# A change to a kernel

A Trainium2 kernel in Tile for eight cores. Each change is traced through the code before it is run; then its result is given, and at the end why.

## The inputs

From the reference program:

~~~python
D_MODEL = 1024
BATCH = 1
SEQ = 512
DEPTH = 1
GRID_W = 64
CTX_LEN = 256
HEAD_DIM = 128
N_Q_HEADS = 4
N_KV_HEADS = 2
Q_PER_KV = N_Q_HEADS // N_KV_HEADS
ATTN_WIDTH = N_Q_HEADS * HEAD_DIM
KV_WIDTH = N_KV_HEADS * HEAD_DIM
AXIS_DIM = HEAD_DIM // 2
ROPE_THETA = 10000.0
Q_BLOCK = 128
CONV_WIDTH = D_MODEL - ATTN_WIDTH
CONV_K = 3
MIX_WIDTH = ATTN_WIDTH + CONV_WIDTH
Q_END = ATTN_WIDTH
K_END = Q_END + KV_WIDTH
KV_END = K_END + KV_WIDTH
CB_END = KV_END + CONV_WIDTH
CC_END = CB_END + CONV_WIDTH
IN_COLS = CC_END + CONV_WIDTH
N_EXPERTS = 32
TOP_K = 4
D_FF = D_MODEL
SWIGLU_LIMIT = 7.0
SWIGLU_ALPHA = 1.702
MOE_BLOCK = 128
N_MOD = 6
NORM_EPS = 1e-6
kernel_name = "hybrid_conv_gqa_moe_prefix_dit_block"
_first_inputs = setup_float32
_narrow_inputs = setup_float32
~~~

The reference program's inputs, by name, type and shape, before any split over the cores:

~~~text
x: bfloat16 [1, 512, 1024]
c: bfloat16 [1, 1024]
ctx: bfloat16 [1, 256, 1024]
c_ctx: bfloat16 [1024]
w_ada: bfloat16 [1, 1024, 6144]
b_ada: bfloat16 [1, 6144]
g_norm1: bfloat16 [1, 1024]
g_norm2: bfloat16 [1, 1024]
w_in: bfloat16 [1, 1024, 2560]
g_q: bfloat16 [1, 128]
g_k: bfloat16 [1, 128]
w_conv: bfloat16 [1, 3, 512]
w_out: bfloat16 [1, 1024, 1024]
w_router: bfloat16 [1, 1024, 32]
b_router: bfloat16 [1, 32]
w_gate_up: bfloat16 [1, 32, 1024, 2048]
b_gate_up: bfloat16 [1, 32, 2048]
w_down: bfloat16 [1, 32, 1024, 1024]
b_down: bfloat16 [1, 32, 1024]
g_final: bfloat16 [1024]
~~~

## The kernel

This version passes the check below.

~~~python
from contextlib import ExitStack
import ml_dtypes
import numpy as np
import concourse.bass as bass
from concourse import mybir
BF = mybir.dt.bfloat16
F32 = mybir.dt.float32
U32 = mybir.dt.uint32
AF = mybir.ActivationFunctionType
OP = mybir.AluOpType
AX = mybir.AxisListType
NCORE = 8
D = 1024
KC = 8
TOK = 64
CTX = 32
KEYS = TOK + CTX
ROWS = KEYS + 2
NE = 4
CAP = 128
EPS = 1e-6
GROUPS = [list(range(8))]
PENALTY = 4096.0
NW = 8
PACE = 2
def input_shard_spec():
    all8 = ("core_a", "core_b", "hbm")
    return {
        "c": (None, all8),
        "c_ctx": (all8,),
        "ctx": (None, all8, None),
        "w_ada": (None, all8, None),
        "w_gate_up": (None, all8, None, None),
        "b_gate_up": (None, all8, None),
        "w_down": (None, all8, None, None),
    }
def _rope_table():
    tab = np.zeros((NCORE, KEYS, 2, 128), np.float32)
    inv = (10000.0 ** (-np.arange(0, 64, 2, dtype=np.float32) / 64.0)).astype(np.float32)
    for r in range(NCORE):
        t = np.arange(TOK, dtype=np.float32)
        ang = np.stack([np.full((TOK, 1), r, np.float32) * inv, t[:, None] * inv], axis=1)
        c, s = np.cos(ang), np.sin(ang)
        cc = np.stack([c, c], axis=2).reshape(TOK, 128)
        ss = np.stack([-s, s], axis=2).reshape(TOK, 128)
        tab[r, :TOK, 0], tab[r, :TOK, 1] = cc, ss
        tab[r, TOK:, 0] = 1.0
    return tab
def _halo_table():
    m = np.ones((NCORE, 128, 2), np.float32)
    m[0, :, 0] = 0.0
    m[NCORE - 1, :, 1] = 0.0
    return m
def _consts_bf():
    ident = np.eye(128, dtype=np.float32)
    upper = np.triu(np.ones((128, 128), np.float32), 1)
    ones = np.ones((128, 128), np.float32)
    eq = np.zeros((128, 4, 64), np.float32)
    for rp in range(128):
        for q in range(4):
            eq[rp, q, q * 16 + rp % 16] = 1.0
    sel = np.zeros((128, 4, 128), np.float32)
    for e in range(4):
        sel[e, e] = 1.0
    return np.concatenate([ident, upper, ones, eq.reshape(128, 256), sel.reshape(128, 512)], axis=1).astype(ml_dtypes.bfloat16)
def _consts_f32():
    ident = np.eye(128, dtype=np.float32)
    iota = np.tile(np.arange(CAP, dtype=np.float32)[None] - PENALTY, (128, 1))
    e32 = np.tile(np.arange(32, dtype=np.float32)[None], (128, 1))
    return np.concatenate([ident, iota, e32], axis=1)
def kernel(tc, ins, outs):
    nc = tc.nc
    out = outs[0]
    PE, DVE, ACT, POOL, SP = (
        mybir.EngineType.PE,
        mybir.EngineType.DVE,
        mybir.EngineType.Activation,
        mybir.EngineType.Pool,
        mybir.EngineType.SP,
    )
    with ExitStack() as st:
        cp = st.enter_context(tc.sbuf_pool(name="cp", bufs=1))
        wp = st.enter_context(tc.sbuf_pool(name="wp", bufs=NW))
        pp = st.enter_context(tc.psum_pool(name="pp", bufs=1))
        def ct(shape, dt, name, tag=None, bufs=None):
            return cp.tile(shape, dt, name=name, tag=tag or name, bufs=bufs or 1)
        pt = mt = ct
        def ps(shape, dt, name):
            return pp.tile(shape, dt, name=name, tag="p1", bufs=8)
        mod1_all = ct([128, 8, 32], F32, "mod1_all")
        mod2_all = ct([128, 8, 32], F32, "mod2_all")
        kT_all = ct([128, 8, 2 * KEYS], BF, "kT_all")
        v_all = ct([KEYS, 8, 256], BF, "v_all")
        xn2_all = ct([128, 4, D], BF, "xn2_all")
        g_all = ct([128, 4, NE], BF, "g_all")
        recv = [ct([128, 4, 512], BF, f"recv{h}") for h in range(2)]
        fin_all = [ct([TOK, 8, 512], BF, f"fin_all{h}") for h in range(2)]
        shared = [mod1_all, mod2_all, kT_all, v_all, xn2_all, g_all, *recv, *fin_all]
        cc = st.enter_context(
            tc.collective(replica_groups=GROUPS, shared_outs=[t[:] for t in shared], sems=10)
        )
        st.enter_context(tc.manual_schedule(engines={PE, DVE, ACT, POOL, SP}))
        sem_i = iter(cc.sems)
        def exchange(dst, src, sizes=None, **kw):
            s = next(sem_i)
            inc = cc.remote_dma_broadcast_einops(dst, src, remote_sem=s, sizes=sizes, **kw)
            cc.wait_inc(s, inc, acquire=[dst])
        paced = []
        def behind(i, j):
            tc.add_manual_dep(
                i.ins,
                j.ins.name,
                mybir.DependencyInfo(mybir.DependencyClass.Sync, mybir.DependencyReason.DATA),
                reason="order of the DMA engines",
            )
        def wload(dst, src, eng=None, after=None):
            i = (eng or nc.sync).dma_start(out=dst, in_=src)
            if len(paced) >= PACE:
                behind(i, paced[-PACE])
            if after is not None:
                behind(i, after)
            paced.append(i)
        def wtile(name):
            return wp.tile([128, 8, 512], BF, name=name, tag="w")
        cbf_d = nc.inline_tensor(_consts_bf(), name="cbf")
        cf_d = nc.inline_tensor(_consts_f32(), name="cf32")
        rope_d = nc.inline_tensor(_rope_table(), name="rope")
        halo_d = nc.inline_tensor(_halo_table(), name="halo")
        c_sb = ct([128, 2], BF, "c_sb")
        nc.sync.dma_start(out=c_sb[:, 0:1], in_=ins["c"][0, :].rearrange("(p k) -> p k", p=128))
        nc.sync.dma_start(out=c_sb[:, 1:2], in_=ins["c_ctx"][:].rearrange("(p k) -> p k", p=128))
        cbf = ct([128, 1152], BF, "cbf_sb")
        wada1 = ct([128, 2048], BF, "wada1")
        wload(wada1[:], ins["w_ada"][0, :, 0:2048], nc.scalar)
        nc.scalar.dma_start(out=cbf[:], in_=cbf_d[:])
        nc.scalar.preload_act_table_set("exp_and_others")
        ident = cbf[:, 0:128]
        upper = cbf[:, 128:256]
        ones = cbf[:, 256:384]
        eqs = cbf[:, 384:640].rearrange("p (q t) -> p q t", q=4)
        sel = cbf[:, 640:1152].rearrange("p (e n) -> p e n", e=4)
        pid = nc.sync.partition_id()
        gpid = nc.gpsimd.partition_id()
        xs = ct([ROWS, D], BF, "xs")
        nc.sync.dma_start(out=xs[0:TOK, :], in_=ins["x"][0, bass.ds(pid * TOK, TOK), :])
        nc.sync.dma_start(out=xs[TOK:KEYS, :], in_=ins["ctx"][0, :, :])
        nc.sync.dma_start(out=xs[KEYS : KEYS + 1, :], in_=ins["x"][0, bass.ds((pid * TOK + 511) % 512, 1), :])
        nc.sync.dma_start(out=xs[KEYS + 1 : ROWS, :], in_=ins["x"][0, bass.ds((pid * TOK + TOK) % 512, 1), :])
        vrow = ct([76, 128], BF, "vrow")
        nc.gpsimd.dma_start(out=vrow[0:48, :], in_=ins["b_ada"][0, :].rearrange("(k p) -> k p", p=128))
        nc.gpsimd.dma_start(out=vrow[48:56, :], in_=ins["g_norm1"][0, :].rearrange("(k p) -> k p", p=128))
        nc.gpsimd.dma_start(out=vrow[56:64, :], in_=ins["g_norm2"][0, :].rearrange("(k p) -> k p", p=128))
        nc.gpsimd.dma_start(out=vrow[64:76, :], in_=ins["w_conv"][0].rearrange("j (b p) -> (j b) p", p=128))
        rope = ct([KEYS, 2, 128], F32, "rope_sb")
        nc.gpsimd.dma_start(out=rope[:], in_=rope_d[bass.ds(gpid, 1), :, :, :].rearrange("o t c f -> (o t) c f"))
        gqk = ct([KEYS, 2, 128], BF, "gqk")
        nc.gpsimd.dma_start(out=gqk[:, 0, :], in_=ins["g_q"][0:1, :].to_broadcast([KEYS, 128]))
        nc.gpsimd.dma_start(out=gqk[:, 1, :], in_=ins["g_k"][0:1, :].to_broadcast([KEYS, 128]))
        win = ins["w_in"][0].rearrange("(k p) n -> p k n", p=128)
        def load_in(lo, name, after=None):
            t = wtile(name)
            wload(t[:], win[:, :, lo : lo + 512], after=after)
            return t
        wkv = load_in(512, "wkv")
        mhalf = ct([128, 4], F32, "mhalf")
        nc.vector.memset(mhalf[:], -0.5)
        bdn = ct([32, D], BF, "bdn")
        def rsqrt_small(dst, src, rows, n):
            nc.gpsimd.tensor_scalar(dst, src, EPS, None, OP.add)
            nc.gpsimd.tensor_tensor(dst, dst, mhalf[0:rows, 0:n], OP.pow)
        th = pt([128, 2], F32, "th")
        nc.scalar.activation(th[:], c_sb[:], AF.Tanh, scale=0.5)
        chalf = pt([128, 2], F32, "chalf")
        nc.vector.tensor_scalar(chalf[:], c_sb[:], 0.5, None, OP.mult)
        sil = pt([128, 2], BF, "sil")
        nc.vector.scalar_tensor_tensor(sil[:], th[:], 1.0, chalf[:], OP.add, OP.mult)
        ps_m1 = ps([128, 32], F32, "ps_m1")
        for b in range(16):
            nc.tensor.matmul(ps_m1[:, 2 * b : 2 * b + 2], wada1[:, b * 128 : b * 128 + 128], sil[:], start=True, stop=True)
        mod1_own = pt([128, 32], F32, "mod1_own")
        made = nc.vector.tensor_copy(mod1_own[:], ps_m1[:])
        junk = pt([128, D], BF, "junk")
        ssx = pt([ROWS, 1], F32, "ssx")
        nc.scalar.activation(junk[0:ROWS, :], xs[:], AF.Square, scale=1.0 / 32, accum_out=ssx[:])
        rsx = pt([ROWS, 1], F32, "rsx")
        exchange(mod1_all[:], mod1_own[:], repeat="R p f -> S p R f")
        rsqrt_small(rsx[:], ssx[:], ROWS, 1)
        wq = load_in(0, "wq", made)
        wada2 = ct([128, 4096], BF, "wada2")
        wload(wada2[:], ins["w_ada"][0, :, 2048:6144])
        xnb = pt([ROWS, D], BF, "xnb")
        nc.vector.tensor_scalar(xnb[:], xs[:], rsx[:], None, OP.mult)
        ps_v = ps([128, 76], BF, "ps_v")
        nc.tensor.transpose(ps_v[:], vrow[:], ident[0:76, 0:76])
        vecT = pt([128, 76], F32, "vecT")
        nc.vector.tensor_copy(vecT[:], ps_v[:])
        g1T, g2T = vecT[:, 48:56], vecT[:, 56:64]
        ps_x = [ps([128, 8, 128], BF, f"ps_x{i}") for i in range(2)]
        for k in range(KC):
            nc.tensor.transpose(ps_x[0][:, k, 0:TOK], xnb[0:TOK, k * 128 : k * 128 + 128], ident[0:TOK, 0:TOK])
            nc.tensor.transpose(
                ps_x[1][:, k, TOK:ROWS], xnb[TOK:ROWS, k * 128 : k * 128 + 128], ident[TOK:ROWS, TOK:ROWS]
            )
        md1 = ct([128, 32], F32, "md1")
        nc.vector.tensor_reduce(md1[:], mod1_all[:].rearrange("p r f -> p f r"), AX.X, OP.add)
        mv = md1[:].rearrange("p (m v) -> p m v", v=2)
        nc.vector.tensor_tensor(mv, mv, vecT[:, 0:16].unsqueeze(2).to_broadcast([128, 16, 2]), OP.add)
        a1 = ct([128, 8, 2], F32, "a1")
        nc.vector.scalar_tensor_tensor(
            a1[:], mv[:, 8:16, :], 1.0, g1T.unsqueeze(2).to_broadcast([128, 8, 2]), OP.add, OP.mult
        )
        hT = pt([128, KC, KEYS], BF, "hT")
        hTc = pt([128, KC, TOK + 2], BF, "hTc")
        for k in range(KC):
            nc.vector.tensor_scalar(hT[:, k, 0:TOK], ps_x[0][:, k, 0:TOK], a1[:, k, 0:1], mv[:, k, 0:1], OP.mult, OP.add)
            nc.scalar.activation(
                hT[:, k, TOK:KEYS], ps_x[1][:, k, TOK:KEYS], AF.Identity, scale=a1[:, k, 1:2], bias=mv[:, k, 1:2]
            )
        vrow2 = ct([64, 128], BF, "vrow2")
        halo = ct([128, 2], F32, "halo_sb")
        cf = ct([128, 288], F32, "cf_sb")
        identf = cf[:, 0:128]
        iota_m = cf[:, 128:256]
        iota_e = cf[:, 256:288]
        wrt = ct([128, KC, 32], BF, "wrt")
        brt = ct([1, 32], BF, "brt")
        gfin = ct([TOK, D], BF, "gfin")
        tabs = {}
        for n, i in (("k", 1), ("q", 0)):
            cg = pt([KEYS, 128], F32, f"cg{n}")
            sg = pt([KEYS, 2, 2, 32], F32, f"sg{n}")
            nc.vector.tensor_tensor(cg[:], rope[:, 0, :], gqk[:, i, :], OP.mult)
            r4 = rope[:, 1, :].rearrange("t (a h f) -> t a h f", a=2, h=2)
            g4 = gqk[:, i, :].rearrange("t (a h f) -> t a h f", a=2, h=2)
            for h in range(2):
                nc.vector.tensor_tensor(sg[:, :, h, :], r4[:, :, h, :], g4[:, :, 1 - h, :], OP.mult)
            tabs[n] = (cg, sg)
        ps_k = ps([KEYS, 256], F32, "ps_k")
        ps_vv = ps([KEYS, 256], F32, "ps_vv")
        for k in range(KC):
            nc.tensor.matmul(ps_vv[:], hT[:, k, :], wkv[:, k, 256:512], start=k == 0, stop=k == 7)
        for k in range(KC):
            nc.tensor.matmul(ps_k[:], hT[:, k, :], wkv[:, k, 0:256], start=k == 0, stop=k == 7)
        v_own = pt([KEYS, 256], BF, "v_own")
        nc.scalar.copy(v_own[:], ps_vv[:])
        exchange(v_all[:], v_own[:], repeat="R t c -> S t R c")
        wcc = load_in(1536, "wcc")
        def norm_rope(src, nh, rows, tab, name):
            cg, sg = tab
            ss = pt([rows, nh], F32, f"ss{name}")
            for h in range(nh):
                nc.scalar.activation(
                    junk[0:rows, 0:128], src[:, h * 128 : h * 128 + 128], AF.Square, scale=128.0**-0.5, accum_out=ss[:, h : h + 1]
                )
            rs = pt([rows, nh], F32, f"rs{name}")
            rsqrt_small(rs[:], ss[:], rows, nh)
            mm = pt([rows, 2, nh, 128], F32, f"mm{name}", "x2" if nh == 4 else None)
            m1, m2 = mm[:, 0], mm[:, 1]
            s3 = src.rearrange("t (h f) -> t h f", h=nh)
            nc.vector.tensor_tensor(m1, s3, cg[0:rows, :].unsqueeze(1).to_broadcast([rows, nh, 128]), OP.mult)
            s5 = src.rearrange("t (n a h f) -> t n a h f", n=nh, a=2, h=2)
            m5 = m2.rearrange("t n (a h f) -> t n a h f", a=2, h=2)
            for h in range(2):
                nc.vector.tensor_tensor(
                    m5[:, :, :, h, :],
                    s5[:, :, :, 1 - h, :],
                    sg[0:rows, :, h, :].unsqueeze(1).to_broadcast([rows, nh, 2, 32]),
                    OP.mult,
                )
            nc.vector.tensor_tensor(m1, m1, m2, OP.add)
            ob = pt([rows, nh, 128], BF, f"ob{name}")
            nc.vector.tensor_tensor(ob[:], m1, rs[:].unsqueeze(2).to_broadcast([rows, nh, 128]), OP.mult)
            return ob
        kb = norm_rope(ps_k[:], 2, KEYS, tabs["k"], "k")
        for k in range(KC):
            nc.scalar.activation(
                hTc[:, k, 0 : TOK + 2 : TOK + 1], ps_x[1][:, k, KEYS:ROWS], AF.Identity, scale=a1[:, k, 0:1], bias=mv[:, k, 0:1]
            )
        nc.gpsimd.tensor_copy(hTc[:, :, 1 : TOK + 1], hT[:, :, 0:TOK])
        ps_q = ps([TOK, 512], F32, "ps_q")
        for k in range(KC):
            nc.tensor.matmul(ps_q[:], hT[:, k, 0:TOK], wq[:, k, :], start=k == 0, stop=k == 7)
        ps_kT = ps([128, 2, KEYS], BF, "ps_kT")
        for g in range(2):
            nc.tensor.transpose(ps_kT[:, g, :], kb[:, g, :], ident[0:KEYS, 0:KEYS])
        kT_own = pt([128, 2, KEYS], BF, "kT_own")
        nc.vector.tensor_copy(kT_own[:], ps_kT[:])
        exchange(kT_all[:], kT_own[:].rearrange("p g t -> p (g t)"), repeat="R p f -> S p R f")
        wcx = load_in(2048, "wcx")
        qb = norm_rope(ps_q[:], 4, TOK, tabs["q"], "q")
        ps_m2 = ps([128, 32], F32, "ps_m2")
        for b in range(32):
            nc.tensor.matmul(ps_m2[:, b : b + 1], wada2[:, b * 128 : b * 128 + 128], sil[:, 0:1], start=True, stop=True)
        mod2_own = pt([128, 32], F32, "mod2_own")
        nc.scalar.copy(mod2_own[:], ps_m2[:])
        exchange(mod2_all[:], mod2_own[:], repeat="R p f -> S p R f")
        wcb = load_in(1024, "wcb")
        wout = []
        for h in range(2):
            t = wtile(f"wout{h}")
            wload(t[:], ins["w_out"][0].rearrange("(k p) n -> p k n", p=128)[:, :, h * 512 : h * 512 + 512])
            wout.append(t)
        nc.gpsimd.dma_start(out=halo[:], in_=halo_d[bass.ds(gpid, 1), :, :].rearrange("o p c -> (o p) c"))
        nc.gpsimd.dma_start(out=wrt[:], in_=ins["w_router"][0].rearrange("(k p) n -> p k n", p=128))
        nc.gpsimd.dma_start(out=brt[:], in_=ins["b_router"][0:1, :])
        nc.gpsimd.dma_start(out=cf[:], in_=cf_d[:])
        nc.gpsimd.dma_start(out=vrow2[:], in_=ins["b_gate_up"][0].rearrange("e (b p) -> (e b) p", p=128))
        nc.gpsimd.dma_start(out=bdn[:], in_=ins["b_down"][0])
        nc.gpsimd.dma_start(
            out=gfin[:], in_=ins["g_final"][:].rearrange("(o n) -> o n", o=1).to_broadcast([TOK, D])
        )
        ps_qT = ps([128, 4, TOK], BF, "ps_qT")
        for h in range(4):
            nc.tensor.transpose(ps_qT[:, h, :], qb[:, h, :], ident[0:TOK, 0:TOK])
        qT = pt([128, 4, TOK], BF, "qT")
        nc.vector.tensor_copy(qT[:], ps_qT[:])
        ps_xr = ps([128, KC, TOK], BF, "ps_xr")
        for k in range(KC):
            nc.tensor.transpose(ps_xr[:, k, :], xs[0:TOK, k * 128 : k * 128 + 128], ident[0:TOK, 0:TOK])
        xT = pt([128, KC, TOK], BF, "xT")
        nc.scalar.copy(xT[:], ps_xr[:])
        mixT = pt([128, KC, TOK], BF, "mixT")
        HT = TOK + 2
        def conv_mm(w, name):
            p_ = ps([128, 4, HT], F32, name)
            for b in range(4):
                for k in range(KC):
                    nc.tensor.matmul(p_[:, b, :], w[:, k, b * 128 : b * 128 + 128], hTc[:, k, :], start=k == 0, stop=k == 7)
            return p_
        kT4 = kT_all[:].rearrange("p r (g t) -> p r g t", g=2)
        sc = 128.0**-0.5
        pTs = pt([KEYS, 2, 8, 128], BF, "pTs", "xg")
        def scores(g):
            p_ = [ps([128, 384], F32, f"ps_s{g}{i}") for i in range(2)]
            for i in range(2):
                nc.tensor.matmul(
                    p_[i][:],
                    qT[:, 2 * g : 2 * g + 2, :].rearrange("p h t -> p (h t)"),
                    kT4[:, 4 * i : 4 * i + 4, g, :],
                    start=True,
                    stop=True,
                )
            return p_
        def softmax(g, p_):
            m2_ = pt([128, 2], F32, f"mxx{g}")
            for i in range(2):
                nc.vector.tensor_reduce(m2_[:, i : i + 1], p_[i][:], AX.X, OP.max)
            mx = pt([128, 1], F32, f"mx{g}")
            nc.vector.tensor_scalar(mx[:], m2_[:, 0:1], m2_[:, 1:2], -sc, OP.max, OP.mult)
            f = pt([128, 768], BF, f"pf{g}")
            s2_ = pt([128, 2], F32, f"smm{g}")
            for i in range(2):
                nc.scalar.activation(
                    f[:, i * 384 : i * 384 + 384], p_[i][:], AF.Exp, scale=sc, bias=mx[:], accum_out=s2_[:, i : i + 1]
                )
            return f, s2_
        def attend(g, f, s_):
            inv = pt([128, 1], F32, f"inv{g}")
            nc.vector.tensor_tensor(inv[:], s_[:, 0:1], s_[:, 1:2], OP.add)
            nc.vector.reciprocal(inv[:], inv[:])
            nc.vector.tensor_scalar(f[:], f[:], inv[:], None, OP.mult)
            ps_pT = [ps([KEYS, 4, 128], BF, f"ps_pT{g}{i}") for i in range(2)]
            for r in range(8):
                nc.tensor.transpose(ps_pT[r // 4][:, r % 4, :], f[:, r * KEYS : r * KEYS + KEYS], ident)
            pT = pTs[:, g]
            nc.vector.tensor_copy(pT[:, 0:4, :], ps_pT[0][:])
            nc.scalar.copy(pT[:, 4:8, :], ps_pT[1][:])
            return pT
        def values(g, pT):
            ps_o = ps([128, 128], F32, f"ps_o{g}")
            for r in range(8):
                nc.tensor.matmul(ps_o[:], v_all[:, r, g * 128 : g * 128 + 128], pT[:, r, :], start=r == 0, stop=r == 7)
            nc.scalar.copy(mixT[:, 2 * g : 2 * g + 2, :].rearrange("p h t -> p (h t)"), ps_o[:])
        ps_s0 = scores(0)
        ps_s1 = scores(1)
        f0, s0 = softmax(0, ps_s0)
        f1, s1 = softmax(1, ps_s1)
        ps_cc = conv_mm(wcc, "ps_cc")
        ccs = pt([128, 4, HT], F32, "ccs")
        nc.scalar.copy(ccs[:], ps_cc[:])
        pT0 = attend(0, f0, s0)
        pT1 = attend(1, f1, s1)
        values(0, pT0)
        values(1, pT1)
        md2 = ct([128, 32], F32, "md2")
        nc.vector.tensor_reduce(md2[:], mod2_all[:].rearrange("p r f -> p f r"), AX.X, OP.add)
        nc.vector.tensor_tensor(md2[:], md2[:], vecT[:, 16:48], OP.add)
        gt1, sh2, sc2, gt2 = (md2[:, 8 * i : 8 * i + 8] for i in range(4))
        a2 = ct([128, 8], F32, "a2")
        nc.vector.scalar_tensor_tensor(a2[:], sc2, 1.0, g2T, OP.add, OP.mult)
        wr2 = ct([128, KC, 32], BF, "wr2")
        nc.vector.tensor_tensor(wr2[:], wrt[:], a2[:].unsqueeze(2).to_broadcast([128, KC, 32]), OP.mult)
        sh2b = pt([128, KC, TOK], BF, "sh2b")
        nc.vector.tensor_copy(sh2b[:], sh2.unsqueeze(2).to_broadcast([128, KC, TOK]))
        ps_cx = conv_mm(wcx, "ps_cx")
        u = pt([128, 4, HT], F32, "u")
        nc.vector.tensor_tensor(u[:], ps_cx[:], ccs[:], OP.mult)
        for i, col in ((0, 0), (1, HT - 1)):
            nc.vector.tensor_scalar(u[:, :, col], u[:, :, col], halo[:, i : i + 1], None, OP.mult)
        y3 = pt([128, 4, TOK], F32, "y3")
        for b in range(4):
            for j in range(3):
                wv = vecT[:, 64 + j * 4 + b : 65 + j * 4 + b]
                if j == 0:
                    nc.vector.tensor_scalar(y3[:, b, :], u[:, b, 0:TOK], wv, None, OP.mult)
                else:
                    nc.vector.scalar_tensor_tensor(y3[:, b, :], u[:, b, j : j + TOK], wv, y3[:, b, :], OP.mult, OP.add)
        ps_cb = conv_mm(wcb, "ps_cb")
        nc.vector.tensor_tensor(mixT[:, 4:8, :], ps_cb[:, :, 1 : TOK + 1], y3[:], OP.mult)
        ps_rb = ps([TOK, 32], F32, "ps_rb")
        nc.tensor.matmul(ps_rb[:], ones[0:1, 0:TOK], brt[:], start=True, stop=False)
        for k in range(KC):
            nc.tensor.matmul(ps_rb[:], sh2b[:, k, :], wrt[:, k, :], start=False, stop=k == 7)
        rb = pt([TOK, 32], F32, "rb")
        nc.vector.tensor_copy(rb[:], ps_rb[:])
        ps_b = ps([128, 64], BF, "ps_b")
        nc.tensor.transpose(ps_b[:], vrow2[:], ident[0:64, 0:64])
        bguT = ct([128, NE, 16], F32, "bguT")
        nc.vector.tensor_copy(bguT[:].rearrange("p e b -> p (e b)"), ps_b[:])
        x1T = ct([128, KC, TOK], F32, "x1T")
        x1b = pt([128, KC, TOK], BF, "x1b")
        sq2 = pt([128, KC, TOK], BF, "sq2")
        ps_n = [ps([TOK, 4, 128], BF, f"ps_n{i}") for i in range(2)]
        for hf in range(2):
            ps_w = ps([128, 4, TOK], F32, f"ps_w{hf}")
            for b in range(4):
                for j, k in enumerate((4, 5, 6, 7, 0, 1, 2, 3)):
                    nc.tensor.matmul(ps_w[:, b, :], wout[hf][:, k, b * 128 : b * 128 + 128], mixT[:, k, :], start=j == 0, stop=j == 7)
            sl = slice(hf * 4, hf * 4 + 4)
            for b in range(4):
                d = hf * 4 + b
                nc.vector.scalar_tensor_tensor(x1T[:, d, :], ps_w[:, b, :], gt1[:, d : d + 1], xT[:, d, :], OP.mult, OP.add)
            nc.scalar.copy(x1b[:, sl, :], x1T[:, sl, :])
            nc.scalar.activation(sq2[:, sl, :], x1T[:, sl, :], AF.Square, scale=1.0 / 32)
            for k in range(hf * 4, hf * 4 + 4):
                nc.tensor.transpose(ps_n[hf][:, k % 4, :], x1b[:, k, :], ident)
        ps_l = ps([TOK, 32], F32, "ps_l")
        ps_q2 = ps([TOK, 1], F32, "ps_q2")
        for k in range(KC):
            nc.tensor.matmul(ps_q2[:], sq2[:, k, :], ones[:, 0:1], start=k == 0, stop=k == 7)
        for k in range(KC):
            nc.tensor.matmul(ps_l[:], x1b[:, k, :], wr2[:, k, :], start=k == 0, stop=k == 7)
        rs2 = pt([TOK, 1], F32, "rs2")
        nc.vector.tensor_scalar(rs2[:], ps_q2[:], EPS, None, OP.add)
        nc.gpsimd.tensor_tensor(rs2[:], rs2[:], mhalf[0:TOK, 0:1], OP.pow)
        xn2 = pt([TOK, D], BF, "xn2", "xnb")
        xn2v = xn2[:].rearrange("t (k n) -> t k n", k=8)
        nc.vector.tensor_scalar(xn2v[:, 0:4, :], ps_n[0][:], rs2[:], None, OP.mult)
        nc.scalar.activation(xn2v[:, 4:8, :], ps_n[1][:], AF.Identity, scale=rs2[:])
        exchange(xn2_all[:], xn2[:], sizes=dict(q=4, p=16), repeat="R (q p) f -> S (R p) q f")
        lg = pt([TOK, 32], F32, "lg")
        nc.vector.scalar_tensor_tensor(lg[:], ps_l[:], rs2[:], rb[:], OP.mult, OP.add)
        m8 = pt([TOK, 8], F32, "m8")
        nc.vector.max(m8[:], lg[:])
        ix = pt([TOK, 8], U32, "ix")
        nc.vector.max_index(ix[:], m8[:], lg[:])
        nm = pt([TOK, 1], F32, "nm")
        nc.vector.tensor_scalar(nm[:], m8[:, 0:1], -1.0, None, OP.mult)
        ixf = pt([TOK, 4], F32, "ixf")
        nc.vector.tensor_copy(ixf[:], ix[:, 0:4])
        e4 = pt([TOK, 4], F32, "e4")
        es = pt([TOK, 1], F32, "es")
        nc.scalar.activation(e4[:], m8[:, 0:4], AF.Exp, bias=nm[:], accum_out=es[:])
        oh = pt([TOK, 4, 32], F32, "oh")
        nc.vector.tensor_tensor(
            oh[:],
            iota_e[0:TOK, :].unsqueeze(1).to_broadcast([TOK, 4, 32]),
            ixf[:].unsqueeze(2).to_broadcast([TOK, 4, 32]),
            OP.is_equal,
        )
        nc.vector.reciprocal(es[:], es[:])
        nc.vector.tensor_tensor(oh[:], oh[:], e4[:].unsqueeze(2).to_broadcast([TOK, 4, 32]), OP.mult)
        gs = pt([TOK, 32], F32, "gs")
        nc.vector.tensor_reduce(gs[:], oh[:].rearrange("t k e -> t e k"), AX.X, OP.add)
        gb = pt([TOK, 32], BF, "gb")
        gated = nc.vector.tensor_scalar(gb[:], gs[:], es[:], None, OP.mult)
        exchange(g_all[:], gb[:], sizes=dict(q=4, p=16), rearrange="R (q p) (S e) -> S (R p) q e")
        gt2b = ct([128, D], F32, "gt2b")
        hi = pt([128, 8], BF, "gt2hi")
        nc.vector.tensor_copy(hi[:], gt2)
        lo = pt([128, 8], F32, "gt2lo")
        nc.vector.tensor_tensor(lo[:], gt2, hi[:], OP.subtract)
        hilo = pt([128, 2, 8, 128], BF, "hilo", "xg")
        hib, lob = hilo[:, 0], hilo[:, 1]
        nc.vector.tensor_copy(hib, hi[:].unsqueeze(2).to_broadcast([128, 8, 128]))
        nc.vector.tensor_copy(lob, lo[:].unsqueeze(2).to_broadcast([128, 8, 128]))
        ps_g = [ps([128, 4, 128], F32, f"ps_g{i}") for i in range(2)]
        for k in range(KC):
            nc.tensor.matmul(ps_g[k // 4][:, k % 4, :], hib[:, k, :], ident, start=True, stop=False)
            nc.tensor.matmul(ps_g[k // 4][:, k % 4, :], lob[:, k, :], ident, start=False, stop=True)
        for i in range(2):
            nc.scalar.mul(gt2b[:, i * 512 : i * 512 + 512].rearrange("p (k n) -> p k n", k=4), ps_g[i][:], 0.5)
        x1 = ct([TOK, D], F32, "x1")
        for i in range(2):
            ps_x1 = ps([TOK, 4, 128], F32, f"ps_x1{i}")
            for k in range(4):
                nc.tensor.transpose(ps_x1[:, k, :], x1T[:, 4 * i + k, :], identf)
            nc.scalar.copy(x1[:, i * 512 : i * 512 + 512].rearrange("t (k n) -> t k n", k=4), ps_x1[:])
        ps_t = ps([32, TOK], BF, "ps_t")
        nc.tensor.transpose(ps_t[:], gb[:], ident[0:TOK, 0:TOK])
        gT = pt([32, TOK], BF, "gT")
        nc.scalar.copy(gT[:], ps_t[:])
        def add_down_bias():
            for i in range(2):
                sl = slice(i * 512, i * 512 + 512)
                p_ = ps([TOK, 512], F32, f"ps_bd{i}")
                nc.tensor.matmul(p_[:], gT[:], bdn[:, sl], start=True, stop=True)
                t_ = mt([TOK, 512], F32, f"bd{i}", "bd")
                nc.vector.scalar_tensor_tensor(t_[:], p_[:], 2.0, gt2b[0:TOK, sl], OP.mult, OP.mult)
                nc.vector.tensor_tensor(x1[:, sl], x1[:, sl], t_[:], OP.add)
        pm = ct([128, 4, NE], F32, "pm")
        mask = pt([128, 4 * NE], BF, "mask")
        nc.vector.tensor_scalar(mask[:], g_all[:].rearrange("p q e -> p (q e)"), 0.0, None, OP.is_gt)
        ps_p = ps([128, 4 * NE], F32, "ps_p")
        for q in range(4):
            sl = slice(q * NE, q * NE + NE)
            nc.tensor.matmul(ps_p[:, sl], upper, mask[:, sl], start=True, stop=q == 0)
            for j in range(q):
                nc.tensor.matmul(ps_p[:, sl], ones, mask[:, j * NE : j * NE + NE], start=False, stop=j == q - 1)
        nc.vector.scalar_tensor_tensor(
            pm[:].rearrange("p q e -> p (q e)"), mask[:], -PENALTY, ps_p[:], OP.mult, OP.add
        )
        y = mt([128, NE, D], BF, "y", "wada2")
        C = mt([128, NE, 4, 128], BF, "C", "wada1")
        S, SG, xe, act = {}, {}, {}, {}
        def make_S(e):
            S[e] = mt([128, 4, 128], BF, f"S{e}", "S", 2)
            nc.vector.tensor_tensor(
                S[e][:],
                pm[:, :, e].unsqueeze(2).to_broadcast([128, 4, 128]),
                iota_m.unsqueeze(1).to_broadcast([128, 4, 128]),
                OP.is_equal,
            )
            SG[e] = mt([128, 4, 128], BF, f"SG{e}", "SG", 2)
            nc.vector.tensor_tensor(SG[e][:], S[e][:], g_all[:, :, e].unsqueeze(2).to_broadcast([128, 4, 128]), OP.mult)
        def dispatch(e):
            p_ = [ps([128, 4, 128], F32, f"ps_xe{e}{i}") for i in range(2)]
            xe[e] = mt([128, KC, 128], BF, f"xe{e}", "xe", 2)
            for k in range(KC):
                for q in range(4):
                    nc.tensor.matmul(p_[k // 4][:, k % 4, :], xn2_all[:, q, k * 128 : k * 128 + 128], S[e][:, q, :], start=q == 0, stop=q == 3)
            for k in range(KC):
                if k < 4:
                    nc.vector.tensor_scalar(xe[e][:, k, :], p_[k // 4][:, k % 4, :], a2[:, k : k + 1], sh2[:, k : k + 1], OP.mult, OP.add)
                else:
                    nc.scalar.activation(
                        xe[e][:, k, :], p_[k // 4][:, k % 4, :], AF.Identity, scale=a2[:, k : k + 1], bias=sh2[:, k : k + 1]
                    )
            ps_c = ps([128, 4, 128], BF, f"ps_c{e}")
            for q in range(4):
                nc.tensor.transpose(ps_c[:, q, :], SG[e][:, q, :], ident)
            nc.scalar.copy(C[:, e, :, :], ps_c[:])
        def load_gu(e, h, g):
            w = wtile(f"gu{e}{h}{g}")
            after = gated if (e, h, g) == (0, 1, 0) else None
            lo = g * 1024 + h * 512
            wload(w[:], ins["w_gate_up"][0, e].rearrange("(k p) n -> p k n", p=128)[:, :, lo : lo + 512], after=after)
            return w
        def load_dn(e, half):
            w = wtile(f"dn{e}{half}")
            wload(w[:], ins["w_down"][0, e].rearrange("(k p) n -> p k n", p=128)[:, :, half * 512 : half * 512 + 512])
            return w
        def gate_up(e, h):
            p_ = [ps([128, 4, 128], F32, f"ps_gu{e}{h}{g}") for g in range(2)]
            w = [load_gu(e, h, 0), load_gu(e, h, 1)]
            for g in range(2):
                for b in range(4):
                    for k in range(KC):
                        nc.tensor.matmul(p_[g][:, b, :], w[g][:, k, b * 128 : b * 128 + 128], xe[e][:, k, :], start=k == 0, stop=k == 7)
            gh = mt([128, 4, 128], F32, f"gh{e}{h}", "gh", 2)
            ln = mt([128, 4, 128], F32, f"ln{e}{h}", "ln", 1)
            tt = mt([128, 4, 128], F32, f"tt{e}{h}", "tt", 1)
            for b in range(4):
                nc.vector.tensor_scalar(gh[:, b, :], p_[0][:, b, :], bguT[:, e, h * 4 + b : h * 4 + b + 1], 7.0, OP.add, OP.min)
            nc.scalar.activation(tt[:], gh[:], AF.Tanh, scale=0.851)
            for b in range(4):
                nc.scalar.activation(ln[:, b, :], p_[1][:, b, :], AF.Identity, bias=bguT[:, e, 8 + h * 4 + b : 9 + h * 4 + b])
            nc.vector.scalar_tensor_tensor(gh[:], tt[:], 1.0, gh[:], OP.add, OP.mult)
            nc.vector.tensor_scalar(ln[:], ln[:], 7.0, -7.0, OP.min, OP.max)
            nc.vector.scalar_tensor_tensor(act[e][:, h * 4 : h * 4 + 4, :], ln[:], 1.0, gh[:], OP.add, OP.mult)
        def down(e, half, dst):
            sl = slice(half * 512, half * 512 + 512)
            wd = load_dn(e, half)
            for k in range(KC):
                nc.tensor.matmul(dst, act[e][:, k, :], wd[:, k, :], start=k == 0, stop=k == 7)
            nc.vector.tensor_tensor(y[:, e, sl], dst, gt2b[:, sl], OP.mult)
        make_S(0)
        dispatch(0)
        for e in range(NE):
            act[e] = mt([128, KC, 128], BF, f"act{e}", "act", 2)
            gate_up(e, 0)
            if e == 1:
                add_down_bias()
            if e + 1 < NE:
                make_S(e + 1)
            gate_up(e, 1)
            if e + 1 < NE:
                dispatch(e + 1)
                for half in range(2):
                    ps_y = ps([128, 512], F32, f"ps_y{e}{half}")
                    down(e, half, ps_y[:])
        x2 = mt([TOK, 2, 512], F32, "x2")
        xg = mt([TOK, 2, 512], F32, "xg")
        ssf = mt([TOK, 2], F32, "ssf")
        comb = [mt([128, 4, 512], BF, f"comb{h}") for h in range(2)]
        for half in range(2):
            sl = slice(half * 512, half * 512 + 512)
            pc = [ps([128, 512], F32, f"ps_cmb{half}{q}") for q in range(4)]
            for q in range(4):
                for e in range(NE - 1):
                    nc.tensor.matmul(pc[q][:], C[:, e, q, :], y[:, e, sl], start=e == 0, stop=False)
            ps_y = ps([128, 512], F32, f"ps_y3{half}")
            down(NE - 1, half, ps_y[:])
            for q in range(4):
                nc.tensor.matmul(pc[q][:], C[:, NE - 1, q, :], y[:, NE - 1, sl], start=False, stop=True)
            for q in range(4):
                if q % 2 == 0:
                    nc.vector.tensor_copy(comb[half][:, q, :], pc[q][:])
                else:
                    nc.scalar.copy(comb[half][:, q, :], pc[q][:])
            exchange(recv[half][:], comb[half][:], sizes=dict(q=4, p=16), rearrange="R (S p) q f -> S (R p) q f")
        for half in range(2):
            sl = slice(half * 512, half * 512 + 512)
            ps_r = ps([TOK, 512], F32, f"ps_r{half}")
            for q in range(4):
                nc.tensor.matmul(ps_r[:], eqs[:, q, :], recv[half][:, q, :], start=q == 0, stop=q == 3)
            nc.vector.tensor_tensor(x2[:, half, :], ps_r[:], x1[:, sl], OP.add)
            nc.scalar.activation(junk[0:TOK, 0:512], x2[:, half, :], AF.Square, scale=1.0 / 32, accum_out=ssf[:, half : half + 1])
            nc.vector.tensor_tensor(xg[:, half, :], x2[:, half, :], gfin[:, sl], OP.mult)
        rf = mt([TOK, 1], F32, "rf")
        nc.vector.scalar_tensor_tensor(rf[:], ssf[:, 0:1], EPS, ssf[:, 1:2], OP.add, OP.add)
        nc.gpsimd.tensor_tensor(rf[:], rf[:], mhalf[0:TOK, 0:1], OP.pow)
        fin = [mt([TOK, 512], BF, f"fin{h}") for h in range(2)]
        nc.vector.tensor_scalar(fin[0][:], xg[:, 0, :], rf[:], None, OP.mult)
        nc.scalar.activation(fin[1][:], xg[:, 1, :], AF.Copy, scale=rf[:])
        for half in range(2):
            exchange(fin_all[half][:], fin[half][:], repeat="R t f -> S t R f")
        for half in range(2):
            nc.sync.dma_start(
                out=out[0].rearrange("(r t) f -> t r f", r=8)[:, :, half * 512 : half * 512 + 512], in_=fin_all[half][:]
            )
~~~

## The check

Each version is built for the chip and then run in the instruction-level simulator with its race detector on. The run must end, and the outputs must be finite and agree with the reference within bounds. A version can fail by a data race, a semaphore race, a deadlock, NaN or inf, wrong values, a read of memory that it has not written, or a refusal by the build. The simulator fills memory that was never written with NaN and refuses most reads of bytes that still belong to an earlier tile. Tile gives a tile its slot at its first write; tiles of one tag take their slots in the order in which the code first writes them, while other ready work may be reordered; a deadlock over slots is found when the kernel is built.

## Change 1, to the kernel above

~~~diff
--- before.py
+++ after.py
@@ -284,9 +284,9 @@
         for g in range(2):
             nc.tensor.transpose(ps_kT[:, g, :], kb[:, g, :], ident[0:KEYS, 0:KEYS])
         kT_own = pt([128, 2, KEYS], BF, "kT_own")
-        nc.vector.tensor_copy(kT_own[:], ps_kT[:])
+        made = nc.vector.tensor_copy(kT_own[:], ps_kT[:])
         exchange(kT_all[:], kT_own[:].rearrange("p g t -> p (g t)"), repeat="R p f -> S p R f")
-        wcx = load_in(2048, "wcx")
+        wcx = load_in(2048, "wcx", made)
         qb = norm_rope(ps_q[:], 4, TOK, tabs["q"], "q")
         ps_m2 = ps([128, 32], F32, "ps_m2")
         for b in range(32):
@@ -371,17 +371,30 @@
             for r in range(8):
                 nc.tensor.matmul(ps_o[:], v_all[:, r, g * 128 : g * 128 + 128], pT[:, r, :], start=r == 0, stop=r == 7)
             nc.scalar.copy(mixT[:, 2 * g : 2 * g + 2, :].rearrange("p h t -> p (h t)"), ps_o[:])
+        ps_cc = conv_mm(wcc, "ps_cc")
+        ccs = pt([128, 4, HT], F32, "ccs")
+        nc.scalar.copy(ccs[:], ps_cc[:])
         ps_s0 = scores(0)
         ps_s1 = scores(1)
         f0, s0 = softmax(0, ps_s0)
         f1, s1 = softmax(1, ps_s1)
-        ps_cc = conv_mm(wcc, "ps_cc")
-        ccs = pt([128, 4, HT], F32, "ccs")
-        nc.scalar.copy(ccs[:], ps_cc[:])
         pT0 = attend(0, f0, s0)
         pT1 = attend(1, f1, s1)
         values(0, pT0)
         values(1, pT1)
+        ps_cx = conv_mm(wcx, "ps_cx")
+        u = pt([128, 4, HT], F32, "u")
+        nc.vector.tensor_tensor(u[:], ps_cx[:], ccs[:], OP.mult)
+        for i, col in ((0, 0), (1, HT - 1)):
+            nc.vector.tensor_scalar(u[:, :, col], u[:, :, col], halo[:, i : i + 1], None, OP.mult)
+        yt = [pt([128, 4, TOK], F32, f"y3{j}") for j in range(3)]
+        for j in range(3):
+            wv = vecT[:, 64 + 4 * j : 68 + 4 * j].unsqueeze(2).to_broadcast([128, 4, TOK])
+            nc.vector.tensor_tensor(yt[j][:], u[:, :, j : j + TOK], wv, OP.mult)
+        nc.vector.tensor_tensor(yt[0][:], yt[0][:], yt[1][:], OP.add)
+        nc.vector.tensor_tensor(yt[0][:], yt[0][:], yt[2][:], OP.add)
+        ps_cb = conv_mm(wcb, "ps_cb")
+        nc.vector.tensor_tensor(mixT[:, 4:8, :], ps_cb[:, :, 1 : TOK + 1], yt[0][:], OP.mult)
         md2 = ct([128, 32], F32, "md2")
         nc.vector.tensor_reduce(md2[:], mod2_all[:].rearrange("p r f -> p f r"), AX.X, OP.add)
         nc.vector.tensor_tensor(md2[:], md2[:], vecT[:, 16:48], OP.add)
@@ -392,21 +405,6 @@
         nc.vector.tensor_tensor(wr2[:], wrt[:], a2[:].unsqueeze(2).to_broadcast([128, KC, 32]), OP.mult)
         sh2b = pt([128, KC, TOK], BF, "sh2b")
         nc.vector.tensor_copy(sh2b[:], sh2.unsqueeze(2).to_broadcast([128, KC, TOK]))
-        ps_cx = conv_mm(wcx, "ps_cx")
-        u = pt([128, 4, HT], F32, "u")
-        nc.vector.tensor_tensor(u[:], ps_cx[:], ccs[:], OP.mult)
-        for i, col in ((0, 0), (1, HT - 1)):
-            nc.vector.tensor_scalar(u[:, :, col], u[:, :, col], halo[:, i : i + 1], None, OP.mult)
-        y3 = pt([128, 4, TOK], F32, "y3")
-        for b in range(4):
-            for j in range(3):
-                wv = vecT[:, 64 + j * 4 + b : 65 + j * 4 + b]
-                if j == 0:
-                    nc.vector.tensor_scalar(y3[:, b, :], u[:, b, 0:TOK], wv, None, OP.mult)
-                else:
-                    nc.vector.scalar_tensor_tensor(y3[:, b, :], u[:, b, j : j + TOK], wv, y3[:, b, :], OP.mult, OP.add)
-        ps_cb = conv_mm(wcb, "ps_cb")
-        nc.vector.tensor_tensor(mixT[:, 4:8, :], ps_cb[:, :, 1 : TOK + 1], y3[:], OP.mult)
         ps_rb = ps([TOK, 32], F32, "ps_rb")
         nc.tensor.matmul(ps_rb[:], ones[0:1, 0:TOK], brt[:], start=True, stop=False)
         for k in range(KC):
@@ -417,6 +415,21 @@
         nc.tensor.transpose(ps_b[:], vrow2[:], ident[0:64, 0:64])
         bguT = ct([128, NE, 16], F32, "bguT")
         nc.vector.tensor_copy(bguT[:].rearrange("p e b -> p (e b)"), ps_b[:])
+        gt2b = ct([128, D], F32, "gt2b")
+        hi = pt([128, 8], BF, "gt2hi")
+        nc.vector.tensor_copy(hi[:], gt2)
+        lo = pt([128, 8], F32, "gt2lo")
+        nc.vector.tensor_tensor(lo[:], gt2, hi[:], OP.subtract)
+        hilo = pt([128, 2, 8, 128], BF, "hilo", "xg")
+        hib, lob = hilo[:, 0], hilo[:, 1]
+        nc.vector.tensor_copy(hib, hi[:].unsqueeze(2).to_broadcast([128, 8, 128]))
+        nc.vector.tensor_copy(lob, lo[:].unsqueeze(2).to_broadcast([128, 8, 128]))
+        ps_g = [ps([128, 4, 128], F32, f"ps_g{i}") for i in range(2)]
+        for k in range(KC):
+            nc.tensor.matmul(ps_g[k // 4][:, k % 4, :], hib[:, k, :], ident, start=True, stop=False)
+            nc.tensor.matmul(ps_g[k // 4][:, k % 4, :], lob[:, k, :], ident, start=False, stop=True)
+        for i in range(2):
+            nc.scalar.mul(gt2b[:, i * 512 : i * 512 + 512].rearrange("p (k n) -> p k n", k=4), ps_g[i][:], 0.5)
         x1T = ct([128, KC, TOK], F32, "x1T")
         x1b = pt([128, KC, TOK], BF, "x1b")
         sq2 = pt([128, KC, TOK], BF, "sq2")
@@ -432,8 +445,8 @@
                 nc.vector.scalar_tensor_tensor(x1T[:, d, :], ps_w[:, b, :], gt1[:, d : d + 1], xT[:, d, :], OP.mult, OP.add)
             nc.scalar.copy(x1b[:, sl, :], x1T[:, sl, :])
             nc.scalar.activation(sq2[:, sl, :], x1T[:, sl, :], AF.Square, scale=1.0 / 32)
-            for k in range(hf * 4, hf * 4 + 4):
-                nc.tensor.transpose(ps_n[hf][:, k % 4, :], x1b[:, k, :], ident)
+        for k in range(KC):
+            nc.tensor.transpose(ps_n[k // 4][:, k % 4, :], x1b[:, k, :], ident)
         ps_l = ps([TOK, 32], F32, "ps_l")
         ps_q2 = ps([TOK, 1], F32, "ps_q2")
         for k in range(KC):
@@ -475,39 +488,6 @@
         gb = pt([TOK, 32], BF, "gb")
         gated = nc.vector.tensor_scalar(gb[:], gs[:], es[:], None, OP.mult)
         exchange(g_all[:], gb[:], sizes=dict(q=4, p=16), rearrange="R (q p) (S e) -> S (R p) q e")
-        gt2b = ct([128, D], F32, "gt2b")
-        hi = pt([128, 8], BF, "gt2hi")
-        nc.vector.tensor_copy(hi[:], gt2)
-        lo = pt([128, 8], F32, "gt2lo")
-        nc.vector.tensor_tensor(lo[:], gt2, hi[:], OP.subtract)
-        hilo = pt([128, 2, 8, 128], BF, "hilo", "xg")
-        hib, lob = hilo[:, 0], hilo[:, 1]
-        nc.vector.tensor_copy(hib, hi[:].unsqueeze(2).to_broadcast([128, 8, 128]))
-        nc.vector.tensor_copy(lob, lo[:].unsqueeze(2).to_broadcast([128, 8, 128]))
-        ps_g = [ps([128, 4, 128], F32, f"ps_g{i}") for i in range(2)]
-        for k in range(KC):
-            nc.tensor.matmul(ps_g[k // 4][:, k % 4, :], hib[:, k, :], ident, start=True, stop=False)
-            nc.tensor.matmul(ps_g[k // 4][:, k % 4, :], lob[:, k, :], ident, start=False, stop=True)
-        for i in range(2):
-            nc.scalar.mul(gt2b[:, i * 512 : i * 512 + 512].rearrange("p (k n) -> p k n", k=4), ps_g[i][:], 0.5)
-        x1 = ct([TOK, D], F32, "x1")
-        for i in range(2):
-            ps_x1 = ps([TOK, 4, 128], F32, f"ps_x1{i}")
-            for k in range(4):
-                nc.tensor.transpose(ps_x1[:, k, :], x1T[:, 4 * i + k, :], identf)
-            nc.scalar.copy(x1[:, i * 512 : i * 512 + 512].rearrange("t (k n) -> t k n", k=4), ps_x1[:])
-        ps_t = ps([32, TOK], BF, "ps_t")
-        nc.tensor.transpose(ps_t[:], gb[:], ident[0:TOK, 0:TOK])
-        gT = pt([32, TOK], BF, "gT")
-        nc.scalar.copy(gT[:], ps_t[:])
-        def add_down_bias():
-            for i in range(2):
-                sl = slice(i * 512, i * 512 + 512)
-                p_ = ps([TOK, 512], F32, f"ps_bd{i}")
-                nc.tensor.matmul(p_[:], gT[:], bdn[:, sl], start=True, stop=True)
-                t_ = mt([TOK, 512], F32, f"bd{i}", "bd")
-                nc.vector.scalar_tensor_tensor(t_[:], p_[:], 2.0, gt2b[0:TOK, sl], OP.mult, OP.mult)
-                nc.vector.tensor_tensor(x1[:, sl], x1[:, sl], t_[:], OP.add)
         pm = ct([128, 4, NE], F32, "pm")
         mask = pt([128, 4 * NE], BF, "mask")
         nc.vector.tensor_scalar(mask[:], g_all[:].rearrange("p q e -> p (q e)"), 0.0, None, OP.is_gt)
@@ -584,8 +564,26 @@
             for k in range(KC):
                 nc.tensor.matmul(dst, act[e][:, k, :], wd[:, k, :], start=k == 0, stop=k == 7)
             nc.vector.tensor_tensor(y[:, e, sl], dst, gt2b[:, sl], OP.mult)
+        def add_down_bias():
+            for i in range(2):
+                sl = slice(i * 512, i * 512 + 512)
+                p_ = ps([TOK, 512], F32, f"ps_bd{i}")
+                nc.tensor.matmul(p_[:], gT[:], bdn[:, sl], start=True, stop=True)
+                t_ = mt([TOK, 512], F32, f"bd{i}", "bd")
+                nc.vector.scalar_tensor_tensor(t_[:], p_[:], 2.0, gt2b[0:TOK, sl], OP.mult, OP.mult)
+                nc.vector.tensor_tensor(x1[:, sl], x1[:, sl], t_[:], OP.add)
         make_S(0)
         dispatch(0)
+        x1 = ct([TOK, D], F32, "x1")
+        for i in range(2):
+            ps_x1 = ps([TOK, 4, 128], F32, f"ps_x1{i}")
+            for k in range(4):
+                nc.tensor.transpose(ps_x1[:, k, :], x1T[:, 4 * i + k, :], identf)
+            nc.scalar.copy(x1[:, i * 512 : i * 512 + 512].rearrange("t (k n) -> t k n", k=4), ps_x1[:])
+        ps_t = ps([32, TOK], BF, "ps_t")
+        nc.tensor.transpose(ps_t[:], gb[:], ident[0:TOK, 0:TOK])
+        gT = pt([32, TOK], BF, "gT")
+        nc.scalar.copy(gT[:], ps_t[:])
         for e in range(NE):
             act[e] = mt([128, KC, 128], BF, f"act{e}", "act", 2)
             gate_up(e, 0)
~~~

### Trace

Step 1. The hunks in order.
- kT hunk: `made` is rebound to the copy into `kT_own`, and the load of `wcx` gains `after=made`. Tag "w" on the SP queue.
- Attention hunk: `conv_mm(wcc)` and `ccs` move before the scores. `ps_cx`, `u`, the halo multiply and `ps_cb` move before `md2`. The tile `y3` becomes three tiles `yt[0..2]`, named y30, y31 and y32, in pool `cp`.
- The old conv block after `sh2b` is removed.
- `gt2b`, `hi`, `lo`, `hilo` (tag "xg") and `ps_g0/1` move ahead of `x1T`.
- The `ps_n` transposes move out of the `hf` loop.
- The old `gt2b`, `x1`, `ps_t`, `gT` and `add_down_bias` texts are removed. `add_down_bias` is redefined after `down`, and `x1`, `ps_t` and `gT` follow `dispatch(0)`.

Step 2. Can the wait of `wcx` on `made` close a cycle? The copy needs `ps_kT`. Its transposes follow the `ps_q` matmuls on PE, which need `wq`, and they read `kb`, which needs `ps_k` and `wkv`. Both loads, and `wcc`, precede `wcx` in SP order. `exchange(kT_all...)` is also written before `wcx`. `wq = load_in(0, "wq", made)` ran with the earlier `made`, so the rebinding does not touch it. `paced[-PACE]` still names an earlier load. No cycle.

Step 3. Weight slots: wkv, wq, wcc, wcx, wcb, wout0, wout1 and gu000 take eight. gu001 is the ninth and needs the slot of wkv, last read by the `ps_k` matmuls far earlier. The order of first writes in tag "w" is unchanged.

Step 4. Does the vectorised convolution compute the same taps? The old scalar was column `64 + j * 4 + b`. The new slice `vecT[:, 64 + 4 * j : 68 + 4 * j]` gives 64..67 for j=0, 68..71 for j=1 and 72..75 for j=2, with b as the second axis. `unsqueeze(2).to_broadcast([128, 4, TOK])` matches `u[:, :, j : j + TOK]`, which for j=2 ends at 66 = HT. The sum yt0+yt1+yt2 has the old order of addition. All operands are SBUF tensors from partition 0, so no quadrant mismatch arises. In the last multiply only `ps_cb` is in PSUM, which respects the one-PSUM-input rule that the Trainium skill states in its PSUM page. Values agree.

Step 5. Who writes the inputs of the moved conv? `hTc` has its ACT halo columns and the POOL copy, both before `ps_q`. `ccs` is written before `u`. `halo` is loaded on the gpsimd queue, written above `ps_qT`. `wcb` is loaded above that too. Every reader follows its writer in the text, and Tile adds the semaphores.

Step 6. PSUM slots, eight of tag "p1". Around attention the order is ps_xr, ps_cc, s00, s01, s10, s11, pT00, pT01, pT10, pT11, o0, o1, cx, cb, rb, b, g0, g1, w0, w1, n0, n1. At s11 at most six tiles are live: xr and cc are freed by ACT copies that stand before the Exp calls on ACT, and the four scores are freed by max on DVE and Exp on ACT. pT00 and pT01 find room, and pT10 may reuse s00. No freeing instruction stands behind the write that needs its bank.

Step 7. The norm section: w0 is released by DVE after four multiply-adds, w1 likewise. n0 and n1 stay live until `xn2`, with q2 and l beside them: four live, room for more. `ps_n[k // 4][:, k % 4, :]` selects the same places as before. Then p, xe00, xe01, c0, x10, x11 and t are each drained by DVE or ACT before the next need. This closes without a cycle.

Step 8. Tag "xg" has one buffer: pTs, hilo, xg. `hilo` is first written after `values(1, pT1)`, the last reader of `pTs`, and its last readers are the `ps_g` matmuls. `xg` comes at the end. `gt2` comes from `md2`, which now precedes the block. `identf` is not used until `ps_x1`.

Step 9. `add_down_bias` reads `x1`, `gT` and `gt2b` when called at e == 1. `x1` and `gT` are bound and written just after `dispatch(0)`, so the name and the bytes exist. `gated` is still bound before `load_gu`. `x1T` is a tile of its own and is intact at the late transposes.

Step 10. Space: three tiles of 4*64*4 = 1024 bytes replace one, a growth of 2048. How much was free? Per partition, padded to 32 bytes, for the passing code:
- Shared: 1024+1024+3072+4096+8192+32+8192+16384 = 42016.
- c_sb 32, cbf 2304, wada1/C 4096, xs 2048, vrow 256, rope 1024, gqk 512, mhalf 32, bdn 2048, th/chalf/sil 96, mod1_own 128, junk 2048, ssx/rsx 64, wada2/y 8192, xnb/xn2 2048: 24928, running 66944.
- vecT 320, md1 128, a1 64, hT 1536, hTc 1056, vrow2 256, halo 32, cf 1152, wrt 512, brt 64, gfin 2048, cg/sg 2048: 9216, running 76160.
- v_own 512, ssk/rsk 64, mmk 2048, obk 512, kT_own 384, ssq/rsq 64, tag x2 4096, obq 1024, mod2_own 128, qT 512, xT 1024, mixT 1024: 11392, running 87552.
- tag xg 4096, pf 3072, softmax columns 256, ccs 1056, md2 128, a2 32, wr2 512, sh2b 1024, u 1056, y3 1024: 12256, running 99808.
- rb 128, bguT 256, x1T 2048, x1b 1024, sq2 1024: 4480. Router tiles rs2, m8, ix, nm, ixf, e4, es 224, lg 128, oh 512, gs 128, gb 64: 1056. Running 105344.
- gt2b 4096, hi/lo 64, x1 4096, gT 128, bd 2048, pm 64, mask 32: 10528, running 115872.
- S 2048, SG 2048, xe 4096, act 4096, gh 4096, ln 2048, tt 2048: 20480, running 136352.
- ssf 32, comb 8192, rf 32, fin 2048: 10304, running 146656.
- wp: 8 * 8192 = 65536, total 212192.

Step 11. The limit: the Trainium skill's SBUF page gives 224 KiB per partition less 16 KiB of descriptor scratch, about 208 KiB, which is 212992 bytes. The passing code leaves 800 bytes. Is there an offsetting release in the diff? `y3` is already subtracted as one of the three. The moved tiles keep their tags and sizes. No tag disappears. `pt` is `ct`, whose tag defaults to the name, so y30, y31 and y32 each hold a separate slot for the whole life of `cp`. The new total is 214240, over by 1248 bytes.

Step 12. Order, values, names, PSUM and semaphores all close. The one fault is the SBUF total, met at allocation before any instruction runs and on every schedule. The remaining doubt is that the skill gives the limit as approximate. The forecast is a refusal by the build for lack of SBUF space.

Verdict before the run: the build refuses it (chance of passing: 17 in 100).

### Result

The version was refused by the build.

~~~text
ValueError: Not enough space for pool "wp" with 64 kb per partition, max_allocated=0 in MemoryType.SB. There was 62.625 kb per partition left
Pool allocated at kernel.py:99
~~~

## Trying a fix

Steps 10 and 11 found this fault. The message's 64 kb is pool `wp`, and 62.625 kb is what `cp` leaves with `y30`, `y31` and `y32` in separate slots: short by 1408 bytes. Tags `x2` and `mmk` hold dead tiles that can take two of them.

~~~diff
--- before.py
+++ after.py
@@ -388,5 +388,5 @@
         for i, col in ((0, 0), (1, HT - 1)):
             nc.vector.tensor_scalar(u[:, :, col], u[:, :, col], halo[:, i : i + 1], None, OP.mult)
-        yt = [pt([128, 4, TOK], F32, f"y3{j}") for j in range(3)]
+        yt = [pt([128, 4, TOK], F32, f"y3{j}", (None, "x2", "mmk")[j]) for j in range(3)]
         for j in range(3):
             wv = vecT[:, 64 + 4 * j : 68 + 4 * j].unsqueeze(2).to_broadcast([128, 4, TOK])
~~~

Moving `y31` and `y32` returns 2048 bytes, so 64.625 kb should remain for the 64 kb of `wp`. Neither shared slot grows: `mmq` and `x2` take 4096 bytes and `mmk` takes 2048. `mmq` and `mmk` are last read by earlier DVE multiplies, and `x2` is first written long after `y31` is added. The new risk is a slot cycle, which this order excludes; a hidden fault in the moved blocks remains possible. Chance of passing: 88 in 100.

The patched version passed the check.

The run confirms that the build finds room and the moved blocks pass the check; the patched version was not run on a chip. Moving `y31` and `y32` was not tested singly, though 1024 bytes from one would fall short of 1408. The patch cures the fault and gives up no printed overlap: the older readers are earlier on DVE. Tag `bd` could instead take the slot of the dead `xs`.

## Why change 1 failed

Each tag of a pool holds its own slots at the size of its largest tile. That is the rule of Tile's pools where no tile is placed with `offset=`, and it shows in `tag=tag or name`; a dead tile under another tag then lends nothing. Before the change the taps were summed into a single `y3`, 1024 bytes, which kept `cp` small enough with 640 bytes to spare.

The trace in hindsight. Steps 10 and 11 decided the case and hold in substance. The printed tiles recount to the trace's 146656 bytes for the passing `cp`.

Step 11 is false in two figures. "The passing code leaves 800 bytes": the message implies 640. "over by 1248 bytes": it is 1408. The 160 bytes between belong to no tile printed, so either something else holds them or the limit, which the Trainium skill gives as about 208 KiB, is lower by that much.

Step 6's "at most six tiles are live" leaves out `ps_m2`: nothing orders its ACT copy into `mod2_own` before the scores, so seven can be live, still within the eight slots. The refusal shows nothing of steps 2 to 9, as no program was built; the pass of the patched version agrees with their conclusions for the moved blocks.

To carry over. When one scratch tile becomes several names in a single-buffer pool of a nearly full SBUF, add the pools in bytes, for each distinct tag its number of buffers times its largest tile, and check whether each new tile can share the tag of one already dead.
